# A change to a kernel

A Trainium2 kernel in raw Bass. Each change is traced through the code before it is run; then its result is given, and at the end why.

## The inputs

From the reference program:

~~~python
D_MODEL = 1024
BATCH = 1
SEQ = 512
DEPTH = 2
EPS = 1e-6
RWKV_HEADS = 8
RWKV_HEAD_DIM = 64
RWKV_DIM = RWKV_HEADS * RWKV_HEAD_DIM
DECAY_LORA = 64
AAA_LORA = 64
GATE_LORA = 160
RWKV_IN = 3 * RWKV_DIM + DECAY_LORA + AAA_LORA + GATE_LORA
GN_EPS = 64e-5
MLA_HEADS = 4
MLA_NOPE = 64
MLA_ROPE = 32
MLA_QK = MLA_NOPE + MLA_ROPE
MLA_V = 64
MLA_DIM = MLA_HEADS * MLA_V
Q_LORA = 192
KV_LORA = 128
MLA_IN = Q_LORA + KV_LORA + MLA_ROPE
ROPE_THETA = 10000.0
Q_BLOCK = 128
GMLP_GROUPS = 4
GMLP_GROUP_DIM = 64
GMLP_DIM = GMLP_GROUPS * GMLP_GROUP_DIM
CHUNK = 128
GMLP_IN = 2 * GMLP_DIM
N_IN = RWKV_IN + MLA_IN + GMLP_IN
D_MIX = RWKV_DIM + MLA_DIM + GMLP_DIM
MEM_TOKENS = 256
MEM_HEADS = 4
MEM_HEAD_DIM = 64
MEM_DIM = MEM_HEADS * MEM_HEAD_DIM
N_GROUPS = 4
EXPERTS_PER_GROUP = 8
N_EXPERTS = N_GROUPS * EXPERTS_PER_GROUP
TOP_K = 2
D_EXPERT = 512
MOE_BLOCK = 128
kernel_name = 'hybrid_rwkv7_mla_gmlp_memxattn_hmoe'
~~~

The reference program's inputs, by name, type and shape:

~~~text
x: float32 [1, 512, 1024]
mem: float32 [1, 256, 1024]
positions: int32 [1, 512]
norm_mix_g: float32 [2, 1024]
w_in: float32 [2, 1024, 2688]
shift_mu: float32 [2, 1824]
rwkv_w0: float32 [2, 512]
rwkv_w_up: float32 [2, 64, 512]
rwkv_a0: float32 [2, 512]
rwkv_a_up: float32 [2, 64, 512]
rwkv_g_up: float32 [2, 160, 512]
rwkv_k_k: float32 [2, 512]
rwkv_k_a: float32 [2, 512]
rwkv_r_k: float32 [2, 8, 64]
rwkv_ln_g: float32 [2, 512]
rwkv_ln_b: float32 [2, 512]
mla_q_norm_g: float32 [2, 192]
mla_w_uq: float32 [2, 192, 384]
mla_kv_norm_g: float32 [2, 128]
mla_w_ukv: float32 [2, 128, 512]
mla_q_g: float32 [2, 96]
mla_k_g: float32 [2, 96]
gmlp_v_norm_g: float32 [2, 256]
gmlp_ws: float32 [2, 4, 128, 128]
gmlp_b: float32 [2, 4, 128]
w_out: float32 [2, 1024, 1024]
mem_norm_g: float32 [1024]
mem_w_kv: float32 [1024, 512]
mem_k_g: float32 [64]
norm_mem_g: float32 [2, 1024]
mem_w_q: float32 [2, 1024, 256]
mem_q_g: float32 [2, 64]
mem_w_o: float32 [2, 256, 1024]
norm_ffn_g: float32 [2, 1024]
moe_w_group: float32 [2, 1024, 4]
moe_b_group: float32 [2, 4]
moe_w_expert: float32 [2, 1024, 32]
moe_b_expert: float32 [2, 32]
moe_w1: float32 [2, 32, 1024, 512]
moe_w3: float32 [2, 32, 1024, 512]
moe_w2: float32 [2, 32, 512, 1024]
~~~

## The kernel

This version passes the check below. Parts that the changes do not touch are left out, as marked.

~~~python
import numpy as np
import concourse.bass as bass
from concourse import mybir
from contextlib import ExitStack
F32 = mybir.dt.float32
I32 = mybir.dt.int32
ALU = mybir.AluOpType
ACT = mybir.ActivationFunctionType
AX = mybir.AxisListType.X
P = 128
DEPTH, SEQ, D = 2, 512, 1024
NT = SEQ // P
KD = D // P
MEM = 256
RC = 4
RH, RN = 8, 64
HEADS = 4
QK, NOPE, HALF = 96, 64, 16
# ... lines 19 to 21 left out
CAP = 64
EPS, GN_EPS = 1e-6, 64e-5
# ... lines 24 to 42 left out
class Chain:
    def __init__(self, sem):
        self.sem, self.n = sem, 0
    def on(self, eng):
        def step(ins):
            self.n += 1
            ins.then_inc(self.sem, 1)
            eng.wait_ge(self.sem, self.n)
        return step
def build(nc, xT_d, memT_d, pos_d, inv_d, colp_d, memcol_d, w_in_d, lora_d, gup_d, gup2_d, wuq_d, wukv_d, wsT_d,
          gb_d, w_out_d, wkv_d, wm_d, wr_d, br_d, we_d, out_d):
    ctx = ExitStack()
    with ctx:
        ys_d = nc.dram_tensor("expert_rows", (NE * CAP, D), F32, kind="Internal").ap()
        def sb(name, shape, dt=F32):
            return ctx.enter_context(nc.sbuf_tensor(name, shape, dt))
        stage = []
        held = [ExitStack()]
        def sem(name):
            stage.append(held[0].enter_context(nc.semaphore(name)))
            return stage[-1]
# ... lines 64 to 81 left out
        B = [ctx.enter_context(nc.psum_tensor(f"bank{i}", [P, 512], F32)) for i in range(8)]
        xT = sb("xT", [P, KD, SEQ])
        hT = sb("hT", [P, KD, SEQ])
        ring = sb("ring", [P, 6, 4096])
        arena = sb("arena", [P, 10880])
        ident = sb("ident", [P, P])
        ones_mean = sb("ones_mean", [P, P])
        ones = sb("ones", [P, P])
        head_sum = sb("head_sum", [P, P])
        head_mean = sb("head_mean", [P, P])
        before = sb("before", [P, P])
        mask4 = sb("mask4", [P, 4, P])
        causal = sb("causal", [P, P])
# ... lines 95 to 100 stand in the diff
        colp = sb("colp", [P, NCOL])
        half0 = sb("half0", [P, 12])
        lora_w = sb("lora_w", [P, 512])
        gup_w = sb("gup_w", [P, 512])
        gup2_w = sb("gup2_w", [32, 512])
        wuq = sb("wuq", [P, 2, HEADS * QK])
        wukv = sb("wukv", [P, 512])
        wr = sb("wr", [P, KD, NG + NE])
        brb = sb("brb", [P, NG + NE])
        memKT = sb("memKT", [P, 2, MEM])
        memV = sb("memV", [P, 2, MEM])
# ... lines 112 to 118 stand in the diff
        kT = arena[:, 2048:4096].rearrange("p (c t) -> p c t", c=RC)
        vT = arena[:, 4096:6144].rearrange("p (c t) -> p c t", c=RC)
        lora = arena[:, 6144:6656]
# ... lines 122 to 128 left out
        def ring_view(unit, first, n):
            return ring[:, unit, first:first + n]
        def fours(ap):
            return ap.rearrange("p (c t) -> p c t", c=RC)
# ... lines 133 to 138 left out
        s_gp = sem("pool_order")
# ... lines 140 to 147 left out
        vch, ach, gch = Chain(s_vc), Chain(s_ac), Chain(s_gp)
# ... lines 149 to 152 left out
        with nc.Block() as block:
            @block.sync
            def _(eng):
                eng.dma_start(xT[:, :, :], xT_d).then_inc(s_in, 16)
                eng.dma_start(memx, memT_d).then_inc(s_in, 16)
                eng.dma_start(memcol, memcol_d).then_inc(s_in, 16)
                eng.dma_start(wkv, wkv_d).then_inc(s_in, 16)
                eng.dma_start(smalli[:, 0:NT], pos_d).then_inc(s_in, 16)
                eng.dma_start(small[:, 0:HALF], inv_d).then_inc(s_in, 16)
                eng.wait_ge(s_in, 16 * 6)
            @block.gpsimd
            def _(eng):
                g = gch.on(eng)
                def fill(t, v):
                    g(eng.memset(t, v))
                def keep(t, pattern, base, cm, op, other):
                    g(eng.affine_select(out=t, in_=t, compare_op=op, fill=other, base=base, pattern=pattern,
                                        channel_multiplier=cm))
                fill(ident[:, :], 0.0)
                keep(ident[:, :], [[-1, P]], 0, 1, ALU.not_equal, 1.0)
                fill(ones[:, :], 1.0)
                fill(ones_mean[:, :], 1.0 / D)
                for t, v in ((head_sum, 1.0), (head_mean, 1.0 / RN)):
                    fill(t[:, :], 0.0)
                    fill(t[0:64, 0:64], v)
                    fill(t[64:128, 64:128], v)
                fill(before[:, :], 1.0)
                keep(before[:, :], [[1, P]], 0, -1, ALU.is_gt, 0.0)
                fill(mask4[:, :, :], 1.0)
# ... lines 182 to 185 left out
                fill(causal[:, :], 0.0)
                keep(causal[:, :], [[-1, P]], 0, 1, ALU.is_ge, -BIG)
                fill(pair1[:, :], 0.0)
                v = pair1[:, :].rearrange("p (a b) -> p a b", b=2)[:, :, 0]
                keep(v, [[-2, 64]], -1, 1, ALU.not_equal, 1.0)
                fill(lvl[:, :, :], 1.0)
                for L in range(6):
                    b = 2 << L
# ... lines 194 to 199 stand in the diff
                g(eng.iota(slot_iota[:, :], pattern=[[1, SEQ]], base=0, channel_multiplier=0,
                           allow_small_or_imprecise_dtypes=True))
                g(eng.iota(slot0[:, :], pattern=[[CAP, NE]], base=0, channel_multiplier=0,
                           allow_small_or_imprecise_dtypes=True))
                fill(epsc[:, 0:1], EPS)
                fill(epsc[:, 1:2], GN_EPS)
                fill(epsc[:, 2:3], 0.0)
                eng.sem_inc(s_gc, 1)
            @block.vector
            def _(eng):
                v = vch.on(eng)
                eng.wait_ge(s_in, 16 * 6)
                pf = small[:, 16:20]
                v(eng.tensor_copy(pf, smalli[:, 0:NT]))
                ang, kq, ang2 = small[:, 32:96], small[:, 96:160], small[:, 160:224]
                v(eng.tensor_tensor(ang.rearrange("p (i j) -> p i j", i=NT),
                                    pf.unsqueeze(2).to_broadcast([P, NT, HALF]),
                                    small[:, 0:HALF].unsqueeze(1).to_broadcast([P, NT, HALF]), ALU.mult))
# ... lines 218 to 230 left out
                eng.sem_inc(s_done, 1)
# ... lines 232 to 244 left out
            def _(eng):
# ... lines 246 to 254 left out
                eng.activation(small[:, 256:512], B[0][:, 0:MEM], ACT.Sqrt, bias=epsc[:, 0:1]).then_inc(s_mrt, 1)
# ... lines 256 to 265 left out
                eng.activation(krs[:, 1, :], B[5][:, 0:MEM], ACT.Sqrt, bias=epsc[:, 0:1]).then_inc(s_mrt, 1)
# ... lines 267 to 294 left out
        s_vc, s_ac, s_gp = layer_sem("dve_order_l"), layer_sem("act_order_l"), layer_sem("pool_order_l")
        vch, ach, gch = Chain(s_vc), Chain(s_ac), Chain(s_gp)
# ... lines 297 to 304 left out
        with nc.Fori(0, DEPTH) as layer:
# ... lines 306 to 328 left out
            def norm_root(eng, n0):
                eng.wait_ge(s_nm, n0 + 1)
                eng.activation(rs4, B[7][:, 0:NT], ACT.Sqrt, bias=epsc[:, 0:1]).then_inc(s_rt, 1)
# ... lines 332 to 337 left out
            def norm_scale(eng, n0, gain):
                eng.wait_ge(s_rt, n0 + 1)
                eng.reciprocal(rs4, rs4).then_inc(s_rr, 1)
                eng.wait_ge(s_rb, n0 + 1)
                for k in range(KD):
                    eng.scalar_tensor_tensor(out=hT[:, k, :], in0=xT[:, k, :], scalar=col(gain, k), in1=B[4][:, :],
                                             op0=ALU.mult, op1=ALU.mult).then_inc(s_h, 1)
# ... lines 345 to 350 stand in the diff
                                            ident[:, :], start=True, stop=True)
                return last
# ... lines 353 to 358 left out
            ring_flat = ring[:, :, :].rearrange("p u n -> p (u n)")
# ... lines 360 to 362 left out
            for c in range(RC):
                dest[c], dest[4 + c], dest[8 + c] = rT[:, c, :], kT[:, c, :], vT[:, c, :]
            NPAR = 7
            X4, X3 = [fours(ring_view(1, 2048 * z, 2048)) for z in range(2)]
            X1, X5 = [fours(ring_view(0, 2048 * z, 2048)) for z in range(2)]
            X2, X6 = [fours(ring_view(2, 2048 * z, 2048)) for z in range(2)]
            AT, bonus = [fours(ring_view(3, 2048 * z, 2048)) for z in range(2)]
            BT = fours(ring_view(5, 2048, 2048))
            kk_sq = BT
            mid = small[:, 0:16].rearrange("p (c n) -> p c n", c=RC)
            lastr = small[:, 16:32].rearrange("p (c n) -> p c n", c=RC)
            fexp = small[:, 32:44].rearrange("p (c n) -> p c n", c=RC)
            sg2 = small[0:32, 64:576]
            s_b1, s_b2, s_b3 = sem("kk_squared"), sem("kk_summed"), sem("kk_floored")
# ... lines 377 to 383 stand in the diff
            def flat(ap):
                return ap.rearrange("p c t -> p (c t)")
# ... lines 386 to 390 left out
            with nc.Block() as block:
                @block.sync
                def _(eng):
                    eng.dma_start(colp[:, :], colp_d[lay].rearrange("a p n -> p (a n)")).then_inc(s_col, 16)
                    for c in (3, 1, 0, 2, 4, 5):
                        c0, w = UNIT_AT[c], UNIT_W[c]
                        eng.dma_start(ins_flat[c], w_in_d[lay, :, KD * c0:KD * (c0 + w)].rearrange("a p n -> p (a n)")
                                      ).then_inc(s_win[c], 16)
                    eng.dma_start(lora_w[:, :], lora_d[lay].rearrange("a p n -> p (a n)")).then_inc(s_par, 16)
                    eng.dma_start(gup_w[:, :], gup_d[lay].rearrange("a p n -> p (a n)")).then_inc(s_par, 16)
                    eng.dma_start(gup2_w[:, :], gup2_d[lay].rearrange("a p n -> p (a n)")).then_inc(s_par, 16)
                    eng.dma_start(wuq[:, :, :], wuq_d[lay].rearrange("a p k n -> p (a k) n")).then_inc(s_par, 16)
                    eng.dma_start(wukv[:, :], wukv_d[lay].rearrange("a p n -> p (a n)")).then_inc(s_par, 16)
                    eng.dma_start(wr[:, :, :], wr_d[lay].rearrange("a p k n -> p (a k) n")).then_inc(s_par, 16)
                    eng.dma_start(brb[:, :], br_d[lay].broadcast_to([P, NG + NE])).then_inc(s_par, 16)
# ... lines 406 to 413 stand in the diff
                    def evict(n):
                        j = TILE_ORDER[n]
                        _, w, _, shifted = TILE[j]
                        eng.wait_ge(s_pj, n + 1)
                        if shifted:
# ... lines 419 to 421 left out
                            eng.activation(shp[:, m % 2, 1:SEQ + 1], B[n % 4][:, :], ACT.Copy).then_inc(s_pad, 1)
# ... lines 423 to 429 left out
                    eng.activation(half0[:, 0:8], colp[:, COLS["w0"]:COLS["w0"] + 8], ACT.Copy, scale=0.5)
                    eng.wait_ge(s_sh, 1)
                    a(eng.activation(lora[0:64, :], lora[0:64, :], ACT.Tanh))
                    eng.sem_inc(s_b5, 1)
                    for n in range(2, 6):
                        evict(n)
                    for c in range(RC):
                        eng.wait_ge(s_ap, c + 1)
                        eng.activation(X4[:, c, :], B[4 + c][:, :], ACT.Tanh, scale=0.5,
                                       bias=half0[:, 4 + c:5 + c]).then_inc(s_ta, 1)
                    evict(6)
                    for c in range(RC):
                        eng.wait_ge(s_wp, c + 1)
                        eng.activation(X3[:, c, :], B[4 + c][:, :], ACT.Tanh, scale=0.5,
                                       bias=half0[:, c:c + 1]).then_inc(s_th, 1)
                    for n in range(7, 10):
                        evict(n)
                    eng.wait_ge(s_b1, 4)
                    eng.activation(flat(kk_sq), flat(X1), ACT.Square).then_inc(s_b2, 1)
                    evict(10)
                    eng.wait_ge(s_b3, 1)
                    eng.activation(hf, hf, ACT.Sqrt).then_inc(s_b4, 1)
                    for n in range(11, 14):
                        evict(n)
                    eng.wait_ge(s_cr, 1)
                    eng.activation(flat(X6), flat(X6), ACT.Exp).then_inc(s_ex, 1)
                    eng.activation(flat(X3), flat(X5), ACT.Exp).then_inc(s_ex, 1)
                    eng.activation(fexp, fexp, ACT.Exp).then_inc(s_ex, 1)
                    evict(14)
                    eng.activation(flat(X2), flat(X5), ACT.Exp, scale=-1.0).then_inc(s_ex, 1)
                    evict(15)
                    eng.wait_ge(s_sh, 15)
                    eng.activation(gd, gd, ACT.Tanh, scale=0.5)
                    a(eng.activation(sg2, t14[0:32, :], ACT.Tanh, scale=0.5))
                    eng.sem_inc(s_b8, 1)
# ... lines 465 to 471 left out
                def _(eng):
                    v = vch.on(eng)
# ... lines 474 to 489 left out
                    eng.wait_ge(s_gp, 1)
# ... lines 491 to 499 left out
                    for c in range(RC):
                        eng.tensor_scalar(X1[:, c, :], kT[:, c, :], col("k_k", c), None, ALU.mult).then_inc(s_b1, 1)
                    for c in range(RC):
# ... lines 503 to 508 left out
                    v(eng.tensor_tensor(chunks(X5), chunks(X5),
                                        small[:, 0:16].unsqueeze(2).to_broadcast([P, 16, P]), ALU.subtract))
# ... lines 511 to 517 stand in the diff
                    shift(11)
                    for c in range(RC):
                        eng.wait_ge(s_b7, c + 1)
                        last = eng.tensor_tensor(X1[:, c, :], X1[:, c, :], B[4 + c][:, :], ALU.mult)
                    last.then_inc(s_kn, 1)
                    shift(12)
# ... lines 524 to 530 left out
                    v(eng.scalar_tensor_tensor(out=flat(AT), in0=flat(X1), scalar=-1.0, in1=flat(X6),
                                               op0=ALU.mult, op1=ALU.mult))
                    v(eng.tensor_tensor(flat(X1), flat(X1), flat(X4), ALU.mult))
                    for c in range(RC):
# ... lines 535 to 538 left out
                    for c in range(RC):
# ... lines 540 to 549 left out
                    for c in range(RC):
                        eng.wait_ge(s_bs, 2 + c)
                        v(eng.tensor_tensor(bonus[:, c, :], B[4 + c][:, :], vT[:, c, :], ALU.mult))
                @block.tensor
                def _(eng):
                    def lora_a():
                        eng.wait_ge(s_par, 16 * NPAR)
                        eng.wait_ge(s_sh, 1)
                        for c in range(RC):
                            nc.tensor.matmul(B[4 + c][:, :], lora_w[64:128, c * P:(c + 1) * P], lora[64:128, :],
                                             start=True, stop=True).then_inc(s_ap, 1)
                    def lora_decay():
                        eng.wait_ge(s_b5, 1)
                        for c in range(RC):
                            eng.wait_ge(s_ta, c + 1)
                            nc.tensor.matmul(B[4 + c][:, :], lora_w[0:64, c * P:(c + 1) * P], lora[0:64, :], start=True,
                                             stop=True).then_inc(s_wp, 1)
# ... lines 567 to 583 stand in the diff
                            eng.wait_ge(s_bp, c + 1)
                            nc.tensor.matmul(B[4 + c][:, :], head_sum[:, :], X4[:, c, :], start=True,
                                             stop=True).then_inc(s_bs, 1)
                    norm_mean(eng, 0, nrm_acc)
                    norm_spread(eng, 0)
                    between = {5: lora_a, 6: lora_decay, 10: kk_sums, 11: kk_spread, NTILE + 1: bonus_sums}
# ... lines 590 to 612 left out
            big = [ring[:, n, :].rearrange("p (h m t) -> p h m t", h=RH, m=4) for n in range(2)]
            XL = [ring_view(2, 1024 * n, 1024).rearrange("p (h t) -> p h t", h=RH) for n in range(2)]
            XU = [ring_view(2, 2048 + 1024 * n, 1024).rearrange("p (h t) -> p h t", h=RH) for n in range(2)]
            h_flat = hT[:, :, :].rearrange("p k t -> p (k t)")
            Vt, Bt, Kt = [[h_flat[:, 512 * (3 * n + q):512 * (3 * n + q) + 512] for n in range(2)] for q in range(3)]
# ... lines 618 to 623 stand in the diff
            s_wbc = sem("tril_ak_v_copied")
            s_tr, s_tc = sem("chunk_transposed"), sem("chunk_copied")
            s_g4, s_gm = sem("products_done"), sem("products_masked")
# ... lines 627 to 637 left out
            def level_rows(L):
                return slice(0, 64) if L == 5 else slice(0, P)
            with nc.Block() as block:
                @block.tensor
                def _(eng):
                    def outputs(n):
                        s, tok = n % 2, slice(n * P, (n + 1) * P)
                        for c in range(RC):
# ... lines 646 to 649 left out
                            for m, Z in ((3, fours(Vt[s])), (2, fours(flat(Um)))):
                                for e in range(2):
                                    rows = slice(64 * e, 64 * e + 64)
# ... lines 653 to 656 left out
                    for n0 in (0, 2):
                        flips, turned, levels = 8 * (n0 // 2), 16 * (n0 // 2), 24 * (n0 // 2)
                        for s in range(2):
# ... lines 660 to 672 left out
                            for h in range(RH):
                                g = RH * n + h
                                rows = slice(64 * (h % 2), 64 * (h % 2) + 64)
                                if g >= 4:
                                    eng.wait_ge(s_gm, g - 3)
                                bank = B[2 + g % 4]
# ... lines 679 to 725 left out
                        for s in range(2):
# ... lines 727 to 737 left out
                            if n < NT - 1:
                                for h in range(RH):
                                    rows = slice(64 * (h % 2), 64 * (h % 2) + 64)
# ... lines 741 to 753 left out
                            if n < NT - 1:
                                for h in range(RH):
                                    rows = slice(64 * (h % 2), 64 * (h % 2) + 64)
# ... lines 757 to 762 left out
                def _(eng):
                    eng.memset(STb[0], 0.0).then_inc(s_bz, 1)
                    eng.memset(STb[1], 0.0).then_inc(s_bz, 1)
# ... lines 766 to 796 left out
                def _(eng):
                    v = vch.on(eng)
                    k = 0
                    for n0 in (0, 2):
# ... lines 801 to 836 left out
                        for s in range(2):
# ... lines 838 to 845 left out
                            kv, bu = [B[b][:, 0:256].rearrange("p (c t) -> p c t", c=RC) for b in (5, 3)]
                            if n:
                                v(eng.tensor_tensor(Stmp, kv, ST[:, :, :], ALU.add))
# ... lines 849 to 853 left out
                            for e in range(2):
                                rows = slice(64 * e, 64 * e + 64)
                                last = eng.tensor_tensor(STb[(n + 1) % 2][rows, :, 64 * e:64 * e + 64], Stmp[rows],
                                                         fexp[rows, :, n:n + 1].to_broadcast([64, RC, RN]), ALU.mult)
                            last.then_inc(s_stc, 1)
                            if n < NT - 2:
                                v(eng.tensor_tensor(ST[:, :, :], Stmp,
                                                    fexp[:, :, n:n + 1].to_broadcast([P, RC, RN]), ALU.mult))
# ... lines 862 to 887 stand in the diff
                        eng.wait_ge(s_gn2, c + 1)
# ... lines 889 to 895 stand in the diff
                    for c in range(RC):
                        eng.wait_ge(s_gn1, c + 1)
                        eng.tensor_tensor(rT[:, c, :], rT[:, c, :], B[c][:, :], ALU.subtract).then_inc(s_gn2, 1)
# ... lines 899 to 905 stand in the diff
                        v(eng.scalar_tensor_tensor(out=X2[:, c, :], in0=X2[:, c, :], scalar=col("ln_b", c),
                                                   in1=bonus[:, c, :], op0=ALU.add, op1=ALU.add))
                        eng.wait_ge(s_gg, c + 1)
                        v(eng.tensor_tensor(hT[:, c, :], X2[:, c, :], B[c][:, :], ALU.mult))
            end_stage()
            q_sb = ring_view(0, 0, 1536).rearrange("p (i h n) -> p i h n", i=NT, h=HEADS)
            k_sb = ring_view(0, 1536, 1536).rearrange("p (i h n) -> p i h n", i=NT, h=HEADS)
            v_sb = ring_view(0, 3072, 1024).rearrange("p (i n) -> p i n", i=NT)
            qT = ring_view(1, 0, 2048).rearrange("p (h t) -> p h t", h=HEADS)
            kTm = ring_view(1, 2048, 2048).rearrange("p (h t) -> p h t", h=HEADS)
            PT = [ring_view(2, 2048 * z, 2048).rearrange("p (j q) -> p j q", j=NT) for z in range(2)]
# ... lines 917 to 922 left out
            gsq = arena[:, 3840:4864].rearrange("p (i n) -> p i n", n=RN)
# ... lines 924 to 953 left out
            def mla_out(eng, h):
                rows = slice(64 * (h % 2), 64 * (h % 2) + 64)
                eng.wait_ge(s_pv, h + 1)
                eng.activation(hT[rows, 4 + h // 2, :], B[4 + h % 2][rows, :], ACT.Copy).then_inc(s_oc, 1)
# ... lines 958 to 971 left out
            def pv(eng, h):
                rows = slice(64 * (h % 2), 64 * (h % 2) + 64)
# ... lines 974 to 980 left out
            with nc.Block() as block:
                @block.sync
                def _(eng):
                    eng.dma_start(wsm, wsT_d[lay].rearrange("a p g n -> p (a g) n")).then_inc(s_gw, 16)
                    for half in range(2):
                        for c in range(2):
                            eng.dma_start(gbb[64 * half:64 * half + 64, c, :],
                                          gb_d[lay, 2 * c + half, :].broadcast_to([64, P])).then_inc(s_gb, 16)
                    for z in range(2):
                        eng.dma_start(ring[:, 3 + z, :], w_out_d[lay, :, 4096 * z:4096 * z + 4096].rearrange("a p n -> p (a n)")
                                      ).then_inc(s_wo[z], 16)
                    eng.dma_start(ring[:, 5, :], wm_d[lay].rearrange("a p n -> p (a n)")).then_inc(s_wm, 16)
                @block.gpsimd
                def _(eng):
                    g = gch.on(eng)
                    eng.memset(lat_w[:, 0:1], 1.0 / 192)
                    g(eng.memset(lat_w[:, 1:2], 1.0 / 192))
                    eng.memset(lat_w[0:32, 0:1], 0.0)
                    g(eng.memset(lat_w[:, 2:3], 1.0 / P))
                    eng.sem_inc(s_lw, 1)
                    eng.wait_ge(s_gw, 16)
                    eng.tensor_tensor(wsm, wsm, mask4[:, 2:3, :].to_broadcast([P, 4, P]),
                                      ALU.mult).then_inc(s_ws, 1)
                @block.scalar
                def _(eng):
# ... lines 1006 to 1010 left out
                    eng.activation(lat[:, 0:8], B[0][:, 0:8], ACT.Sqrt, bias=epsc[:, 0:1]).then_inc(s_l3, 1)
                    for i in range(NT):
                        eng.wait_ge(s_up, i + 1)
                        eng.wait_ge(s_l4, 1)
                        eng.activation(q_sb[:, i, :, :], B[1 + i][:, 0:384].rearrange("p (h n) -> p h n", h=HEADS),
                                       ACT.Copy, scale=lat[:, 2 * i:2 * i + 1]).then_inc(s_upc, 1)
                    for i in range(NT):
                        eng.wait_ge(s_up, 4 + i + 1)
                        src = B[(5 + i) % 8][:, :].rearrange("p (h n) -> p h n", h=HEADS)
                        eng.activation(k_sb[:, i, :, 0:NOPE], src[:, :, 0:NOPE], ACT.Copy,
                                       scale=lat[:, 2 * i + 1:2 * i + 2])
                        eng.activation(v_sb[:, i, :].rearrange("p (h n) -> p h n", h=HEADS), src[:, :, NOPE:P],
                                       ACT.Copy, scale=lat[:, 2 * i + 1:2 * i + 2]).then_inc(s_upc, 1)
# ... lines 1024 to 1026 left out
                    eng.activation(gsq, gv.rearrange("p i (g n) -> p (i g) n", n=RN), ACT.Square).then_inc(s_gq, 1)
                    for z, src in enumerate((q_sb, k_sb)):
# ... lines 1029 to 1031 left out
                        eng.activation(qk_sq, src.rearrange("p i h n -> p (i h) n"), ACT.Square).then_inc(s_r1, 1)
# ... lines 1033 to 1036 left out
                    eng.sem_inc(s_r3, 1)
                    for z in range(8):
                        eng.wait_ge(s_qt, z + 1)
                        dst = (qT if z < 4 else kTm)[0:QK, z % 4, :]
                        eng.activation(dst, B[z][0:QK, :], ACT.Copy,
                                       scale=col("q_g" if z < 4 else "k_g")[0:QK, :]).then_inc(s_qc, 1)
                    n = 0
                    for h in range(HEADS):
                        for i in range(NT):
# ... lines 1046 to 1049 left out
                            eng.activation(Pm[n % 2][:, 0:w], B[n % 2][:, 0:w], ACT.Exp, scale=SC,
                                           bias=mx[:, n:n + 1], accum_out=sm[:, n:n + 1]).then_inc(s_ex2, 1)
# ... lines 1052 to 1059 left out
                def _(eng):
# ... lines 1061 to 1069 left out
                    eng.reciprocal(lat[:, 0:8], lat[:, 0:8]).then_inc(s_l4, 1)
# ... lines 1071 to 1087 left out
                    eng.sem_inc(s_r0, 1)
                    eng.wait_ge(s_upc, 8)
                    eng.sem_inc(s_r0, 1)
                    eng.wait_ge(s_gq, 1)
                    v(eng.tensor_reduce(g_rs, gsq, AX, ALU.add))
                    eng.sem_inc(s_gs, 1)
                    for z in range(2):
                        eng.wait_ge(s_r1, z + 1)
                        v(eng.tensor_reduce(qk_rs[:, 16 * z:16 * z + 16], qk_sq, AX, ALU.add))
                        eng.sem_inc(s_r2, 1)
# ... lines 1098 to 1105 left out
                    eng.tensor_tensor(f, f, g_rs.unsqueeze(2).to_broadcast([P, 16, RN]), ALU.mult).then_inc(s_gn, 1)
# ... lines 1107 to 1127 left out
                def _(eng):
# ... lines 1129 to 1149 left out
                    for z in range(8):
                        eng.wait_ge(s_qn, z // 4 + 1)
                        src = (q_sb, k_sb)[z // 4]
# ... lines 1153 to 1200 left out
            SCX = float(RN) ** -0.5
# ... lines 1202 to 1221 left out
            def pv_x(eng, h):
                rows = slice(64 * (h % 2), 64 * (h % 2) + 64)
# ... lines 1224 to 1236 left out
            def out_x(eng, h):
                rows = slice(64 * (h % 2), 64 * (h % 2) + 64)
                eng.wait_ge(s_xv, h + 1)
                eng.activation(oX[rows, h // 2, :], B[6 + h % 2][rows, :], ACT.Copy).then_inc(s_xo, 1)
# ... lines 1241 to 1246 left out
            with nc.Block() as block:
                @block.sync
                def _(eng):
                    for j in range(3):
                        load_unit(eng, 0, j, 0, s_e[j])
                @block.tensor
                def _(eng):
# ... lines 1254 to 1284 left out
                    for h in range(HEADS):
                        rows = slice(64 * (h % 2), 64 * (h % 2) + 64)
# ... lines 1287 to 1309 left out
                def _(eng):
# ... lines 1311 to 1317 left out
                    eng.activation(xf, B[2][:, 0:16], ACT.Sqrt, bias=epsc[:, 0:1]).then_inc(s_q3, 1)
                    for h in range(HEADS):
# ... lines 1320 to 1322 left out
                        for i in range(NT):
                            n = 4 * h + i
                            eng.activation(Px[h % 2][:, i, :],
                                           B[2 * (h % 2) + i // 2][:, (i % 2) * MEM:(i % 2 + 1) * MEM], ACT.Exp,
                                           scale=SCX, bias=mxx[:, n:n + 1], accum_out=smx[:, n:n + 1]
# ... lines 1328 to 1337 left out
                def _(eng):
# ... lines 1339 to 1348 left out
                    for c in range(2):
                        if c == 0:
                            eng.wait_ge(s_q3, 1)
                            eng.reciprocal(xf, xf).then_inc(s_q5, 1)
# ... lines 1353 to 1411 left out
            with nc.Block() as block:
                @block.sync
                def _(eng):
                    for j in range(3):
                        load_unit(eng, 1, j, 1, s_e[3 + j])
# ... lines 1417 to 1446 left out
                def _(eng):
                    norm_root(eng, 2)
                    for z in range(2 * NT):
                        eng.wait_ge(s_ht, z + 1)
                        eng.activation(htok[:, z // 2, 512 * (z % 2):512 * (z % 2) + 512], B[3 + z % 4][:, :],
                                       ACT.Copy).then_inc(s_htc, 1)
                    eng.wait_ge(s_gd, 1)
                    eng.activation(eg, eg, ACT.Exp).then_inc(s_ge2, 1)
                    eng.wait_ge(s_ed, 1)
                    eng.activation(ratio, ratio, ACT.Exp).then_inc(s_ee, 1)
                @block.vector
                def _(eng):
# ... lines 1459 to 1472 left out
                    eng.sem_inc(s_gd, 1)
# ... lines 1474 to 1481 left out
                    eng.sem_inc(s_rt2, 1)
                    v(eng.tensor_tensor(ratio, m2, m1, ALU.subtract))
                    eng.sem_inc(s_ed, 1)
# ... lines 1485 to 1576 left out
            with nc.Block() as block:
                @block.sync
                def _(eng):
                    eng.sem_inc(s_yo[0], 32)
                    eng.sem_inc(s_yo[1], 32)
                    def turn(g, u, more):
                        z = u % 2
                        if more:
                            eng.wait_ge(s_ua, GE * g + (u + 1))
                            load_unit(eng, z, 0, GE * g + (u + 2), s_e[3 * z])
                            eng.wait_ge(s_mu, GE * g + (u + 1))
                            load_unit(eng, z, 1, GE * g + (u + 2), s_e[3 * z + 1])
                            eng.wait_ge(s_dn, GE * g + (u + 1))
                            load_unit(eng, z, 2, GE * g + (u + 2), s_e[3 * z + 2])
                        eng.wait_ge(s_ys, GE * g + (u + 3))
                        store_rows(eng, z, GE * g + u)
                    with eng.Fori(0, GROUPS - 1) as g:
                        for u in range(GE):
                            turn(g, u, True)
                    for u in range(GE):
                        turn(GROUPS - 1, u, u < GE - 2)
                    for z in range(2):
                        eng.wait_ge(s_yo[z], 32 * (NE // 2 + 1))
# ... lines 1600 to 1639 left out
                def _(eng):
                    def turn(g, u):
                        w = u % 2
                        eng.wait_ge(s_mu, GE * g + (u + 1))
                        eng.activation(hr[w], b_up[w][:, :], ACT.Copy).then_inc(s_hr, 1)
                        eng.wait_ge(s_th, GE * g + (u + 1))
                        eng.activation(sg[w], up_half(b_flip[w], 0), ACT.Silu).then_inc(s_sg, 1)
                    with eng.Fori(0, GROUPS) as g:
                        eng.activation(small[:, 628:629], epsc[:, 2:3], ACT.Silu)
                        for u in range(GE):
                            turn(g, u)
                @block.vector
                def _(eng):
                    eng.sem_inc(s_ys, 2)
# ... lines 1654 to 1683 left out
            with nc.If(n_more > 0):
                with nc.Fori(0, n_more) as j:
                    e = nc.values_load(smalli[0:1, bass.ds(16 + j, 1)], min_val=0, max_val=NE - 1)
                    b = nc.values_load(smalli[0:1, bass.ds(32 + j, 1)], min_val=1, max_val=SEQ // CAP - 1)
                    with nc.Block() as block:
                        @block.sync
                        def _(eng):
                            for j in range(3):
                                load_unit(eng, 0, j, e, o_sem["w"])
                            eng.wait_ge(o_sem["w"], 48)
                        @block.tensor
                        def _(eng):
                            eng.wait_ge(o_sem["sel"], 1)
                            pe_gather0().then_inc(o_sem["g"], 1)
                            eng.wait_ge(o_sem["xr"], 1)
                            pe_flip(B[2], xr0).then_inc(o_sem["tx"], 1)
                            eng.wait_ge(o_sem["w"], 48)
                            eng.wait_ge(o_sem["xg"], 1)
                            pe_up0().then_inc(o_sem["up"], 1)
                            eng.wait_ge(o_sem["hr"], 1)
                            pe_flip(B[4], hr[0]).then_inc(o_sem["th"], 1)
                            eng.wait_ge(o_sem["hid"], 1)
                            pe_down(0, B[5]).then_inc(o_sem["dn"], 1)
                            eng.wait_ge(o_sem["sp"], 1)
                            pe_flip(B[1], hr[1]).then_inc(o_sem["spt"], 1)
                            eng.wait_ge(o_sem["spc"], 1)
                            eng.wait_ge(o_sem["ys"], 1)
                            for k in range(KD):
                                rows = slice(CAP * (k // 4), CAP * (k // 4) + CAP)
                                nc.tensor.matmul(B[k][:, :], ysb[0][rows, (k % 4) * P:(k % 4 + 1) * P],
                                                 spread[rows, :], start=True,
                                                 stop=True).then_inc(o_sem["add"], 1)
                        @block.scalar
                        def _(eng):
                            eng.wait_ge(o_sem["g"], 1)
                            eng.activation(xr0, B[0][:, :], ACT.Copy).then_inc(o_sem["xr"], 1)
                            eng.wait_ge(o_sem["up"], 1)
                            eng.activation(hr[0], B[3][:, :], ACT.Copy).then_inc(o_sem["hr"], 1)
                            eng.wait_ge(o_sem["th"], 1)
                            eng.activation(sg[0], up_half(B[4], 0), ACT.Silu).then_inc(o_sem["sg"], 1)
                            eng.wait_ge(o_sem["spt"], 1)
                            eng.activation(spread, B[1][:, :], ACT.Copy).then_inc(o_sem["spc"], 1)
# ... lines 1726 to 1745 left out
                                eng.wait_ge(o_sem["add"], k + 1)
# ... lines 1747 to 1759 left out
                def _(eng):
                    for i in range(NT):
                        for k in range(2):
                            eng.indirect_dma_start(out=yg[k][i], out_offset=None, in_=ys_d,
                                                   in_offset=bass.IndirectOffsetOnAxis(ap=slots_i[k][:, i:i + 1],
                                                                                       axis=0)).then_inc(s_ygs[i], 16)
                @block.vector
                def _(eng):
                    v = vch.on(eng)
                    for i in range(NT):
                        eng.wait_ge(s_ygs[i], 32 * layer + 32)
                        v(eng.tensor_scalar(yg[0][i], yg[0][i], gate1[:, i:i + 1], None, ALU.mult))
                        eng.scalar_tensor_tensor(out=yg[0][i], in0=yg[1][i], scalar=gate2[:, i:i + 1], in1=yg[0][i],
                                                 op0=ALU.mult, op1=ALU.add).then_inc(s_cb, 1)
                        if i:
                            add_rows(eng, i - 1)
                    add_rows(eng, NT - 1)
                @block.tensor
                def _(eng):
                    for i in range(NT):
                        eng.wait_ge(s_cb, i + 1)
                        for half in range(2):
                            for k in range(4):
                                kk = 4 * half + k
                                last = nc.tensor.transpose(B[2 * i + half][:, k * P:(k + 1) * P],
                                                           yg[0][i][:, kk * P:(kk + 1) * P], ident[:, :])
                        last.then_inc(s_cf, 1)
# ... lines 1787 to 1791 left out
            def _(eng):
                eng.dma_start(out_d, xT[:, :, :]).then_inc(s_out, 16)
                eng.wait_ge(s_out, 16)
_F = np.float32
def pack(inputs):
# ... lines 1797 to 1822 left out
    def rows(a):
# ... lines 1824 to 1859 left out
~~~

## The check

Each version is built for the chip and then run in the instruction-level simulator with its race detector on. The run must end, and the outputs must be finite and agree with the reference within bounds. A version can fail by a data race, a semaphore race, a deadlock, NaN or inf, wrong values, a read of memory that it has not written, or a refusal by the build. The simulator fills memory that was never written with NaN and refuses most reads of bytes that still belong to an earlier tile.

## Change 1, to the kernel above

~~~diff
--- before.py
+++ after.py
@@ -95,6 +95,7 @@
         pair1 = sb("pair1", [P, P])
         lvl = sb("lvl", [P, 6, 64])
         scan_keep = sb("scan_keep", [P, SEQ])
+        head_pick = sb("head_pick", [P, RC, 32])
         slot_iota = sb("slot_iota", [P, SEQ])
         slot0 = sb("slot0", [P, NE])
         epsc = sb("epsc", [P, 3])
@@ -112,7 +113,6 @@
         cosT = sb("cosT", [P, NT, HALF])
         sinT = sb("sinT", [P, NT, HALF])
         shp = sb("shift_in", [P, 2, SEQ + 1])
-        ST = sb("ST", [P, RC, RN])
         small = sb("small", [P, 640])
         smalli = sb("smalli", [P, 64], I32)
         rT = arena[:, 0:2048].rearrange("p (c t) -> p c t", c=RC)
@@ -194,6 +194,10 @@
                     v = lvl[:, L, :].rearrange("p (a j) -> p a j", j=b)
                     keep(v, [[-2 * b, 64 // b], [0, b]], 0, 1, ALU.is_ge, 0.0)
                     keep(v, [[2 * b, 64 // b], [0, b]], b, -1, ALU.is_gt, 0.0)
+                fill(head_pick[:, :, :], 0.0)
+                for c in range(RC):
+                    for e in range(2):
+                        fill(head_pick[64 * e:64 * e + 64, c, 2 * c + e:2 * c + e + 1], 1.0)
                 fill(scan_keep[:, :], 1.0)
                 for n in range(NT):
                     fill(scan_keep[:, n * P:n * P + 1], 0.0)
@@ -345,6 +349,18 @@
             def head_sums(bank, j, src, weight):
                 return nc.tensor.matmul(bank[:, 2 * j:2 * j + 2], src, weight.rearrange("p (e n) -> p e n", e=2)
                                         [:, :, 0], start=True, stop=True)
+            head_give = ring[:, 5, 1536:2048].rearrange("p (c n) -> p c n", c=RC)
+            def heads_summed(bank, src):
+                for c in range(RC):
+                    for i in range(NT):
+                        last = nc.tensor.matmul(bank[32 * i:32 * i + 32, 0:P], head_pick[:, c, :],
+                                                src[:, c, i * P:(i + 1) * P], start=c == 0, stop=c == RC - 1)
+                return last
+            def heads_given(bank, c, src):
+                for i in range(NT):
+                    last = nc.tensor.matmul(bank[:, i * P:(i + 1) * P], head_give[32 * i:32 * i + 32, c, :],
+                                            src[32 * i:32 * i + 32, :], start=True, stop=True)
+                return last
             def head_spread(out, src):
                 for e in range(2):
                     last = nc.tensor.matmul(out[RN * e:RN * (e + 1), :], src[:, e:e + 1].to_broadcast([P, RN]),
@@ -377,7 +393,8 @@
             s_b4, s_b5 = sem("kk_root"), sem("lora_tanh")
             s_b6, s_b7, s_b8 = sem("kk_factors"), sem("kk_factors_spread"), sem("gate_tanh")
             s_kn = sem("kk_normed")
-            hf = small[:, 576:608]
+            hf = ring[:, 5, 2048:2048 + P]
+            s_hg = sem("head_give_ready")
             s_wp, s_ap, s_th, s_ta = sem("decay_lora"), sem("a_lora"), sem("decay_tanh"), sem("a_tanh")
             s_cr, s_ex, s_bp, s_bs, s_el = (sem("cum_ready"), sem("decay_exps"), sem("bonus_product"),
                                             sem("bonus_summed"), sem("elementwise_done"))
@@ -406,8 +423,14 @@
                     eng.wait_ge(s_par, 16 * NPAR)
                 @block.gpsimd
                 def _(eng):
-                    eng.memset(shp[:, :, 0:1], 0.0).then_inc(s_gp, 1)
-                    gch.n += 1
+                    g = gch.on(eng)
+                    g(eng.memset(shp[:, :, 0:1], 0.0))
+                    g(eng.memset(head_give[:, :, :], 0.0))
+                    for i in range(NT):
+                        v = head_give[:, :, :].rearrange("p c (e n) -> p c e n", e=2)
+                        g(eng.affine_select(out=v, in_=v, compare_op=ALU.not_equal, fill=1.0, base=-32 * i,
+                                            pattern=[[-2, RC], [-1, 2], [0, RN]], channel_multiplier=1))
+                    eng.sem_inc(s_hg, 1)
                 @block.scalar
                 def _(eng):
                     a = ach.on(eng)
@@ -511,7 +534,7 @@
                     v(eng.tensor_copy(lastr, cum[:, :, :, P - 1]))
                     v(eng.tensor_tensor(fexp, lastr[:, :, 0:3], mid[:, :, 1:4], ALU.add))
                     eng.wait_ge(s_bs, 1)
-                    eng.tensor_scalar(hf, B[4][:, 0:32], 1e-24, None, ALU.max).then_inc(s_b3, 1)
+                    eng.tensor_scalar(hf, B[4][:, 0:P], 1e-24, None, ALU.max).then_inc(s_b3, 1)
                     shift(10)
                     eng.wait_ge(s_b4, 1)
                     eng.reciprocal(hf, hf).then_inc(s_b6, 1)
@@ -567,17 +590,12 @@
                     def kk_sums():
                         eng.wait_ge(s_b2, 1)
                         eng.wait_ge(s_th, 4)
-                        for c in range(RC):
-                            for i in range(NT):
-                                last = head_sums(B[4], 4 * c + i, kk_sq[:, c, i * P:(i + 1) * P], head_sum)
-                        last.then_inc(s_bs, 1)
+                        heads_summed(B[4], kk_sq).then_inc(s_bs, 1)
                     def kk_spread():
+                        eng.wait_ge(s_hg, 1)
                         eng.wait_ge(s_b6, 1)
                         for c in range(RC):
-                            for i in range(NT):
-                                j = 2 * (4 * c + i)
-                                last = head_spread(B[4 + c][:, i * P:(i + 1) * P], hf[:, j:j + 2])
-                            last.then_inc(s_b7, 1)
+                            heads_given(B[4 + c], c, hf).then_inc(s_b7, 1)
                     def bonus_sums():
                         eng.wait_ge(s_kn, 1)
                         for c in range(RC):
@@ -618,6 +636,7 @@
             T1 = [ring_view(4, 1280 + 1024 * n, 1024).rearrange("p (h t) -> p h t", h=RH) for n in range(2)]
             Wm = [ap.rearrange("p (h t) -> p h t", h=RH) for ap in (ring_view(4, 0, 512), h_flat[:, 3584:4096])]
             Um = ring_view(4, 512, 512).rearrange("p (h t) -> p h t", h=RH)
+            ST = ring_view(5, 0, 256).rearrange("p (c t) -> p c t", c=RC)
             Stmp = ring_view(4, 1024, 256).rearrange("p (c t) -> p c t", c=RC)
             STb = [ap.rearrange("p (c t) -> p c t", c=RC) for ap in (ring_view(4, 3328, 512), h_flat[:, 3072:3584])]
             s_bz, s_wb, s_kv = sem("state_blocks_zeroed"), sem("tril_ak_v"), sem("state_kv")
@@ -862,26 +881,22 @@
             s_gn1, s_gn2, s_gn3, s_gn4 = sem("gn_mean"), sem("gn_centred"), sem("gn_squared"), sem("gn_var")
             s_gn5, s_gn6, s_gg = sem("gn_root"), sem("gn_factors"), sem("gate_done")
             s_gn7 = sem("gn_factors_spread")
+            gn_rs = ring_view(1, 0, P)
             with nc.Block() as block:
                 @block.tensor
                 def _(eng):
                     for c in range(RC):
                         nc.tensor.matmul(B[c][:, :], head_mean[:, :], rT[:, c, :], start=True,
                                          stop=True).then_inc(s_gn1, 1)
+                    eng.wait_ge(s_gn3, RC)
+                    heads_summed(B[4], X1).then_inc(s_gn4, 1)
                     for c in range(RC):
-                        eng.wait_ge(s_gn3, c + 1)
-                        for i in range(NT):
-                            last = head_sums(B[4], 4 * c + i, X1[:, c, i * P:(i + 1) * P], head_mean)
-                    last.then_inc(s_gn4, 1)
-                    eng.wait_ge(s_gn6, 1)
-                    for c in range(RC):
-                        for i in range(NT):
-                            j = 2 * (4 * c + i)
-                            last = head_spread(B[4 + c][:, i * P:(i + 1) * P], hf[:, j:j + 2])
-                        last.then_inc(s_gn7, 1)
                         nc.tensor.matmul(B[c][:, :], gup_w[:, c * P:(c + 1) * P], gd, start=True, stop=False)
                         nc.tensor.matmul(B[c][:, :], gup2_w[:, c * P:(c + 1) * P], sg2, start=False,
                                          stop=True).then_inc(s_gg, 1)
+                    eng.wait_ge(s_gn6, 1)
+                    for c in range(RC):
+                        heads_given(B[4 + c], c, gn_rs).then_inc(s_gn7, 1)
                 @block.scalar
                 def _(eng):
                     for c in range(RC):
@@ -889,7 +904,7 @@
                         eng.activation(X1[:, c, :], rT[:, c, :], ACT.Square).then_inc(s_gn3, 1)
                     eng.activation(small[:, 628:629], epsc[:, 0:1], ACT.Sqrt)
                     eng.wait_ge(s_gn4, 1)
-                    eng.activation(hf, B[4][:, 0:32], ACT.Sqrt, bias=epsc[:, 1:2]).then_inc(s_gn5, 1)
+                    eng.activation(gn_rs, B[4][:, 0:P], ACT.Sqrt, scale=1.0 / RN, bias=epsc[:, 1:2]).then_inc(s_gn5, 1)
                 @block.vector
                 def _(eng):
                     v = vch.on(eng)
@@ -899,7 +914,7 @@
                     for c in range(RC):
                         if c == 0:
                             eng.wait_ge(s_gn5, 1)
-                            eng.reciprocal(hf, hf).then_inc(s_gn6, 1)
+                            eng.reciprocal(gn_rs, gn_rs).then_inc(s_gn6, 1)
                         eng.wait_ge(s_gn7, c + 1)
                         v(eng.scalar_tensor_tensor(out=X2[:, c, :], in0=rT[:, c, :], scalar=col("ln_g", c),
                                                    in1=B[4 + c][:, :], op0=ALU.mult, op1=ALU.mult))
~~~

### Trace

1. The diff, hunk by hunk.
- `head_pick` [P, 4, 32] is added in SBUF (512 B per partition). `ST` [P, 4, 64] is removed (1024 B).
- The setup gpsimd block fills `head_pick` with 0 and then eight ones blocks.
- New `head_give` = ring unit 5, columns 1536:2048. New helpers `heads_summed` and `heads_given`.
- `hf` moves from `small[:, 576:608]` to ring unit 5, 2048:2176. Semaphore `s_hg` is added.
- The layer gpsimd block chains a memset and four `affine_select`s on `head_give`, then increments `s_hg`.
- The vector floor reads `B[4][:, 0:P]`.
- `kk_sums` and `kk_spread` use the helpers.
- `ST` becomes ring unit 5, 0:256.
- Group norm: `gn_rs` = ring unit 1, 0:128. The gate matmuls move ahead of the `s_gn6` wait, the sqrt gets `scale=1.0 / RN`, and the reciprocal works on `gn_rs`.

2. Space. SBUF changes by +512 − 1024 bytes, so it shrinks. `head_pick`, `head_give`, `hf`, `ST` and `gn_rs` all lie in SBUF tensors and are float32.

3. Does `head_pick` hold the right pattern? For c=0 the ones sit on rows 0:64 in column 0 and rows 64:128 in column 1. For c=1 they are in columns 2 and 3, and for c=3 in columns 6 and 7. Columns 8..31 stay 0. The fills are chained, and `eng.sem_inc(s_gc, 1)` follows in the setup block, before the layer loop.

4. Does `head_give` match? The predicate is −32i + p − 2c − e, and equality gives 1. For i=0, c=0, p=0 fills e=0 and p=1 fills e=1. For i=3, c=3, p=102 and 103 are filled. Row 32i+2c+e therefore carries 64 ones at columns 64e onward, which is what `heads_given` needs. Each `affine_select` sits behind the previous chain wait, so the in-place passes are ordered. `s_hg` is incremented after the last wait, and `kk_spread` waits for it.

5. The `s_gp` count. Before, it reached 1. Now it reaches 6, and `gch.n` follows through `Chain`. The vector `eng.wait_ge(s_gp, 1)` wants the shp memset, which is still the first increment from that one engine. The later MLA `g(...)` steps wait for 7 and up. How the semaphore is cleared per layer is left out.

6. Overlays in unit 5. The input width is 1824 + 352 + 512 = 2688, or 21504 columns with KD=8. That is five units of 4096 plus 1024, provided the units are 512 wide. Unit 5's weights then stay below 1536; `UNIT_W` and `nrm_acc` are not printed. `hf` covers the start of `kk_sq`/`BT`. The floor writes `hf` after `s_bs` reaches 1, when the sums have read `kk_sq`. `BT` is left out; the printed X1 normalisation waits `s_b7` through 4 before the products that follow. No conflict is visible.

7. `ST` in unit 5, 0:256: the printed write is under `if n < NT - 2` and the read under `if n:`. So n=0 writes before n=1 reads, and n=1 before n=2. The input weights were consumed in an earlier block. `head_give` must live until group norm; the printed load of `ring[:, 5, :]` is only in the later MLA block. The lines after `STb` that could use 1536:2048 are partly left out.

8. `heads_summed` in PSUM. For c=0 it writes `bank[0:32]`, `[32:64]`, `[64:96]`, `[96:128]` with start, and c=1..3 accumulate. Do the four open groups clear each other? The Trainium skill's PSUM page says that the start flag clears written-bits per bank and per 32-partition quadrant, and here each group owns one quadrant. These matmuls contract over all 128 rows and differ only in column tile, which that page allows within a bank. The values: rows 8..31 of each quadrant are exact zeros, so kk gives a floor of 1e-24, a root of 1e-12 and a reciprocal of 1e12, times a zero weight. This is finite. Group norm gives sqrt(sum/64 + GN_EPS), the old mean by another route.

9. `heads_given` in PSUM. With c=0 in `kk_spread`:
- i=0: lhsT `head_give[0:32, 0, :]`, rhs `hf[0:32, :]`, output `B[4][:, 0:128]`;
- i=1: operands at partitions 32:64, output `B[4][:, 128:256]`;
- i=2: operands at 64:96, output `B[4][:, 256:384]`;
- i=3: operands at 96:128, output `B[4][:, 384:512]`.
Each has K=32 and M=128, so the row tiles are 0, 32, 64 and 96, and every output covers all four quadrants of one 2 KiB bank. Does anything keep them apart? The four are issued back to back, and only the last carries `.then_inc(s_b7, 1)`. No wait stands between them. The Trainium skill's TensorE page says that matmuls of disjoint row groups run at the same time, starting about 4 ns apart. Its in-order completion does not prevent overlap while they stream. The PSUM page says different row tiles may not access one bank at the same time, disjoint columns notwithstanding, and that software must synchronise them. With 128 fp32 columns this lies in the measured range that raises the collision error.

10. Does the replaced code have this pattern? `head_spread` took `src[:, e:e + 1].to_broadcast([P, RN])`, a K=128 operand, and split only the output by rows 64e; those are column tiles. Elsewhere, memory attention, which slices by `rows`, puts odd and even heads in different banks, `B[2 * (h % 2) + i // 2]`. The overflow add uses a new `B[k]` per k. The gate pair mixes K=128 with K=32 at rows 0:32, which share array rows. The new helper alone, among the printed lines, sends disjoint row tiles to one bank without a wait.

11. Remaining order in group norm. The gate matmuls overwrite `B[c]` after `s_gn3` reaches 4. Each square waited on `s_gn2`, so the vector reads of `B[c]` are finished. `heads_given` overwrites `B[4]` after `s_gn6`, behind the root's read. `gn_rs` lies in unit 1, away from `X1`, `X2` and `bonus`. There is no cycle: the roots depend on `s_gn4`, which precedes the gate matmuls. The same four-row-tile pattern recurs here for c=0..3.

12. Weighing. The arithmetic, the counts and the printed overlays hold. The one fault is step 9: unordered TensorE writes from different row tiles to one PSUM bank, met first in `kk_spread` of layer 0 and again in group norm. The forecast is a PSUM bank conflict, reported as a data race. The doubt is whether the detector models row tiles of the same engine.

Verdict before the run: it fails with a data race (chance of passing: 29 in 100).

### Result

The version failed with a data race.

~~~text
PsumBankConflict: PSUM bank conflict (core 0): PE WRITE(bank4) and the earlier PE WRITE(bank4) both use PSUM bank 4, partitions 0-31, and nothing orders them: the earlier instruction is PE instruction #171 and engine PE is only synchronized with PE instructions through #162. PSUM collision: two Tensor Engine matmuls from different row tiles (stationary operands at SBUF partitions 0 and 32, tiling mode 32x128) write the same PSUM bank quadrant (partitions 0-127 and 0-127) without ordering. The PE array runs different row tiles of one tiling mode concurrently; on trn2 this is NRT error 1004 (PSUM_COLLISION) at 4 or more fp32 columns per matmul and silently wrong sums at 1-2 columns.
Prior Instruction I-928 :  PE Matmult wait:S[kk_factors]>=1 out=[dt.float32@bank4_set:[[512, 128], [1, 128]]] in=[dt.float32@ring_set+22528:[[24576, 32], [1, 128]], dt.float32@ring_set+22016:[[24576, 32], [1, 128]]] start_tensor_calc=True stop_tensor_calc=True tile_size=(32, 128) tile_position=(0, 0) 
Current Instruction I-929 :  PE Matmult out=[dt.float32@bank4_set+128:[[512, 128], [1, 128]]] in=[dt.float32@ring_set+808960:[[24576, 32], [1, 128]], dt.float32@ring_set+808448:[[24576, 32], [1, 128]]] start_tensor_calc=True stop_tensor_calc=True tile_size=(32, 128) tile_position=(32, 0) 
~~~

## Trying a fix

Step 9 found this fault. PE #171 and its prior, I-929 and I-928, are `heads_given` with `i=1` and `i=0` in `kk_spread`: stationary partitions 32 and 0, one bank 4, columns 128 and 0. Giving each row tile `i` its own bank `B[4 + i]` also mends group norm.

~~~diff
--- before.py
+++ after.py
@@ -357,7 +357,7 @@
                                                 src[:, c, i * P:(i + 1) * P], start=c == 0, stop=c == RC - 1)
                 return last
-            def heads_given(bank, c, src):
-                for i in range(NT):
-                    last = nc.tensor.matmul(bank[:, i * P:(i + 1) * P], head_give[32 * i:32 * i + 32, c, :],
+            def heads_given(i, src):
+                for c in range(RC):
+                    last = nc.tensor.matmul(B[4 + i][:, c * P:(c + 1) * P], head_give[32 * i:32 * i + 32, c, :],
                                             src[32 * i:32 * i + 32, :], start=True, stop=True)
                 return last
@@ -540,7 +540,8 @@
                     eng.reciprocal(hf, hf).then_inc(s_b6, 1)
                     shift(11)
-                    for c in range(RC):
-                        eng.wait_ge(s_b7, c + 1)
-                        last = eng.tensor_tensor(X1[:, c, :], X1[:, c, :], B[4 + c][:, :], ALU.mult)
+                    for i in range(NT):
+                        eng.wait_ge(s_b7, i + 1)
+                        last = eng.tensor_tensor(X1[:, :, i * P:(i + 1) * P], X1[:, :, i * P:(i + 1) * P],
+                                                 fours(B[4 + i][:, :]), ALU.mult)
                     last.then_inc(s_kn, 1)
                     shift(12)
@@ -595,6 +596,6 @@
                         eng.wait_ge(s_hg, 1)
                         eng.wait_ge(s_b6, 1)
-                        for c in range(RC):
-                            heads_given(B[4 + c], c, hf).then_inc(s_b7, 1)
+                        for i in range(NT):
+                            heads_given(i, hf).then_inc(s_b7, 1)
                     def bonus_sums():
                         eng.wait_ge(s_kn, 1)
@@ -896,6 +897,6 @@
                                          stop=True).then_inc(s_gg, 1)
                     eng.wait_ge(s_gn6, 1)
-                    for c in range(RC):
-                        heads_given(B[4 + c], c, gn_rs).then_inc(s_gn7, 1)
+                    for i in range(NT):
+                        heads_given(i, gn_rs).then_inc(s_gn7, 1)
                 @block.scalar
                 def _(eng):
@@ -916,7 +917,11 @@
                             eng.wait_ge(s_gn5, 1)
                             eng.reciprocal(gn_rs, gn_rs).then_inc(s_gn6, 1)
-                        eng.wait_ge(s_gn7, c + 1)
-                        v(eng.scalar_tensor_tensor(out=X2[:, c, :], in0=rT[:, c, :], scalar=col("ln_g", c),
-                                                   in1=B[4 + c][:, :], op0=ALU.mult, op1=ALU.mult))
+                        eng.wait_ge(s_gn7, NT)
+                        for i in range(NT):
+                            last = eng.scalar_tensor_tensor(out=X2[:, c, i * P:(i + 1) * P],
+                                                            in0=rT[:, c, i * P:(i + 1) * P], scalar=col("ln_g", c),
+                                                            in1=B[4 + i][:, c * P:(c + 1) * P],
+                                                            op0=ALU.mult, op1=ALU.mult)
+                        v(last)
                         v(eng.scalar_tensor_tensor(out=X2[:, c, :], in0=X2[:, c, :], scalar=col("ln_b", c),
                                                    in1=bonus[:, c, :], op0=ALU.add, op1=ALU.add))
~~~

Every bank now receives one row tile, and the readers follow the new layout: the kk product reads a finished bank per `i`, group norm waits for all four before it slices them by `c`. Semaphore totals and SBUF space stay the same. The remaining risk is a fault the first stop hid, chiefly a left-out user of unit 5 columns 1536:2048 or of `ST`'s place, since the run stopped in layer 0. Chance of passing: 80 in 100.

The patched version passed the check.

The patched version passed, so in the simulator the bank conflict is gone and the unit 5 overlays that the forecast feared hold; it was not run on a chip. The patch cures the fault and keeps the change. It gives up an overlap: group norm's first `ln_g` product waits for all four `s_gn7` counts. The fix's text pairs PE #171 with I-929, but the message calls the earlier instruction PE #171, so it is I-928, the matmul with `i=0`. The group-norm hunks were not run alone. The forecast's doubt about unit 5 rested on left-out lines.

## Why change 1 failed

The rule is on the Trainium skill's PSUM page and in the message: matmuls from different row tiles may not write one bank and quadrant at once. Queue order does not separate them, and disjoint columns do not help. Before the change, `head_spread` used a K=128 operand, so its two matmuls differed only in column tile.

A chip would be harmed too: the skill page measured error 1004 at 4 or more fp32 columns per matmul, and here there are 128.

The trace in hindsight. The forecast was right, and step 9 decided it; step 10 rightly contrasted the K=128 `head_spread`. The doubt in step 12, whether the detector models row tiles of one engine, is settled by the message. The group-norm recurrence named in step 11 was not reached by the failing run. The patched version mends it through the same helper; the wait for all four counts orders the reads, since each `c` now reads a slice of all four banks. It keeps `heads_summed`, `head_give`, the unit-5 `ST` and the chained Pool steps, so what steps 4, 5, 7 and 8 conclude holds in the simulator. Steps 5, 6 and 7 rested partly on left-out lines, and so did the memory-attention remark in step 10.

To carry over. When a change slices matmul operands to fewer than 128 rows, such as blocks of 32 or 64, at different start partitions, check that unordered matmuls from different row tiles of one tiling mode do not write the same PSUM bank and quadrant, even in disjoint columns.
